# A change to a kernel

A Trainium2 kernel in raw Bass. Each change is traced through the code before it is run; then its result is given, and at the end why.

## The inputs

From the reference program:

~~~python
D_MODEL = 1024
BATCH = 1
SEQ = 256
DEPTH = 2
DEC_BATCH = 8
DEC_SEQ = 8
PAST_LEN = 2048
PAGE_SIZE = 128
HEAD_DIM = 64
N_HEADS = 8
N_KV_HEADS = 2
GROUP = N_HEADS // N_KV_HEADS
ATTN_DIM = N_HEADS * HEAD_DIM
KV_DIM = N_KV_HEADS * HEAD_DIM
WINDOW = 128
ATTN_SCALE = HEAD_DIM ** -0.5
CONV_DIM = 256
CONV_WIDTH = 3
N_MEM = 256
MEM_HEADS = 4
MEM_DIM = MEM_HEADS * HEAD_DIM
N_BRANCH = 3
IN_DIM = ATTN_DIM + 2 * KV_DIM + 3 * CONV_DIM + MEM_DIM + N_BRANCH * D_MODEL
D_FF = 2816
N_EXPERTS = 8
TOP_K = 2
N_DENSE = (DEPTH + 1) // 2
N_MOE = DEPTH // 2
ALPHA = (2 * DEPTH) ** 0.25
BETA = (8 * DEPTH) ** -0.25
LN_EPS = 1e-5
kernel_name = "hybrid_swa_sink_shortconv_memxattn_moe_deepnorm_step"
~~~

The reference program's inputs, by name, type and shape:

~~~text
x_prompt: float32 [1, 256, 1024]
x_sample: float32 [8, 8, 1024]
mem_prompt: float32 [1, 256, 1024]
cache_win_k: float32 [2, 8, 128, 2, 64]
cache_win_v: float32 [2, 8, 128, 2, 64]
cache_conv: float32 [2, 8, 2, 256]
cache_mem_k: float32 [2, 8, 256, 4, 64]
cache_mem_v: float32 [2, 8, 256, 4, 64]
w_in: float32 [2, 1024, 4864]
conv_w: float32 [2, 3, 256]
sink: float32 [2, 8]
p_attn: float32 [2, 512, 1024]
p_conv: float32 [2, 256, 1024]
p_mem: float32 [2, 256, 1024]
w_o: float32 [2, 1024, 1024]
w_mem_k: float32 [2, 1024, 256]
w_mem_v: float32 [2, 1024, 256]
ln1_g: float32 [2, 1024]
ln1_b: float32 [2, 1024]
ln2_g: float32 [2, 1024]
ln2_b: float32 [2, 1024]
ffn_w_gate: float32 [1, 1024, 2816]
ffn_w_up: float32 [1, 1024, 2816]
ffn_w_down: float32 [1, 2816, 1024]
router_w: float32 [1, 1024, 8]
router_b: float32 [1, 8]
exp_w_gate: float32 [1, 8, 1024, 2816]
exp_w_up: float32 [1, 8, 1024, 2816]
exp_w_down: float32 [1, 8, 2816, 1024]
~~~

## The kernel

This version passes the check below. Parts that the changes do not touch are left out, as marked.

~~~python
from contextlib import ExitStack
import concourse.bass as bass
from concourse import mybir
F32 = mybir.dt.float32
F32R = mybir.dt.float32r
BF16 = mybir.dt.bfloat16
I32 = mybir.dt.int32
U32 = mybir.dt.uint32
ALU = mybir.AluOpType
ACT = mybir.ActivationFunctionType
AX = mybir.AxisListType.X
P = 128
D = 1024
KD = D // P
# ... lines 15 to 18 left out
T = NP + NS
HD = 64
NEG = -1.0e30
SCALE = HD ** -0.5
# ... lines 23 to 36 left out
FIRST_COLUMNS = tuple(slice(256 * k0, 256 * k1) for k0, k1 in FIRST_PARTS)
# ... lines 38 to 61 left out
        at, width = HIDDEN[h]
# ... lines 63 to 90 left out
LAST_PARTS = ((slice(0, D),), (slice(0, 512), slice(512, D)))
# ... lines 92 to 117 left out
    after = {0: [], 1: [("event", "memk", 0, 0)], 3: []}
# ... lines 119 to 131 left out
        after[w].sort(key=lambda x: 3 if x[0] == "event" and x[1] != "probs" else order[x[0]])
# ... lines 133 to 164 left out
def columns(n):
    kind, _, i = STREAM[n]
    return slice(0, 256 * (DOWN_K[i % 3][1] - DOWN_K[i % 3][0]) if kind == "fd" else UNIT)
def build_trunk(nc, A, O):
    with ExitStack() as ctx:
# ... lines 170 to 185 left out
        def sem(name):
            return ctx.enter_context(nc.semaphore(name))
# ... lines 188 to 196 left out
        mean_of = take("mean_of", [P, P])
# ... lines 198 to 224 left out
        hbc = at("hbc", [P, 6, T], F32, place["at"] - 4 * KD * T)
        qT = take("qT", [P, 4, NP])
        qS = take("qS", [P, NB, 4, TS])
        qmT = take("qmT", [P, 2, NP])
        qm_diag = take("qm_diag", [P, 2, NB, 32])
        kvT = take("kvT", [P, 2, T])
        uext = take("uext", [P, 2, NP + 2 + NB * (TS + 2)])
        sc = take("sc", [P, 4, 256])
        pT = take("pT", [P, 2, 512])
        oah_at = place["at"]
        oah = take("oah", [P, 4, T], F32R)
        oal = take("oal", [P, 4, T], F32R)
        omh = take("omh", [P, 2, T], F32R)
        oml = take("oml", [P, 2, T], F32R)
        och = take("och", [P, 2, T], F32R)
        ocl = take("ocl", [P, 2, T], F32R)
        kvtok = take("kvtok", [P, 2, 3, P])
        kstage = take("kstage", [P, 4, 2, 256])
        otok = take("otok", [P, 256])
        mem_kT_at = place["at"]
        mem_kT = take("mem_kT", [P, 4, 2, 256])
        win_kT = at("win_kT", [P, NB, P], F32, mem_kT_at)
        win_v = at("win_v", [P, NB, P], F32, mem_kT_at + 4096)
        mem_v = take("mem_v", [P, 4, 2, 256])
        ustage = at("ustage", [16, 256], F32, mix_at + 4 * 14 * T)
        wstage = at("wstage", [P, NB, P], F32, place["at"] - 4 * 3 * 2048)
        xstage = at("xstage", [P, 3, D], F32, mix_at)
        mstage = at("mstage", [P, 2, D], F32, mix_at + 12288)
        mTh = at("mTh", [P, KD, NP], F32R, oah_at)
        mTl = at("mTl", [P, KD, NP], F32R, oah_at + 8192)
        mtok = at("mtok", [P, 2, 2, 256], F32, mix_at + 36864)
        vstage = at("vstage", [76, P], F32, mix_at + 40960)
        hTh = at("hTh", [P, 22, T], F32R, mix_at)
        hTl = at("hTl", [P, 22, T], F32R, mix_at + 4 * 22 * T)
        silu = at("silu", [P, 2, 2, T], F32, mix_at + 8 * 22 * T)
        hfull = at("hfull", [P, 2, 2, T], F32, mix_at + 8 * 22 * T + 16 * T)
        stats_at = (mix_at + 4 * KD * T, mix_at + 8 * 22 * T)
        stats = [at(f"stats{i}", [P, 6, T], F32, stats_at[i]) for i in range(2)]
# ... lines 263 to 269 stand in the diff
        vl = at("vl", [P, KD, TV], F32R, mix_at + 8 * KD * T + 4 * KD * TV)
        rscale = stats[0][:, S1, :]
        fold_mean, fold_sq, fold_dev, fold_rstd = (std[:, FOLD * i:FOLD * i + FOLD] for i in range(4))
        place["at"] = scratch_at
        rows_at = place["at"]
        xtokh = take("xtokh", [P, 2, D], F32R)
        xtokl = take("xtokl", [P, 2, D], F32R)
        xsam = take("xsam", [P, D], F32R)
        xel = take("xel", [P, KD, 2 * P], F32R)
        acc = take("acc", [P, 3, D])
        heh = take("heh", [P, 14, P], F32R)
        hel = take("hel", [P, 14, P], F32R)
        sil = take("sil", [P, 2, 512])
        ygh_at = place["at"]
        ygh = take("ygh", [P, 2, D], F32R)
        ygl = take("ygl", [P, 2, D], F32R)
        slot = take("slot", [P, 2, 3 * P], F32R)
        logit = take("logit", [P, 3, NE])
        top = take("top", [P, 3, 8])
        topi = take("topi", [P, 3, 8], U32)
        topf = take("topf", [P, 3, 8])
        pair = take("pair", [P, 3, 4])
        oh1 = take("oh1", [P, 3, NE])
        oh2 = take("oh2", [P, 3, NE])
        chosen = take("chosen", [P, 3, NE])
        posm = take("posm", [P, 3, NE])
        gates = take("gates", [P, 3, ROUNDS * NE + 2])
        pos = take("pos", [P, 3, ROUNDS * NE + 2])
        gs = take("gs", [P, 2])
        stat = take("stat", [P, 3, 4])
        total_i = take("total_i", [P, 1], I32)
        moe_end = place["at"]
        place["at"] = small_at
        chosenb = take("chosenb", [P, 3, NE], BF16)
        pcur = take("pcur", [P, 3, 2])
        gcur = take("gcur", [P, 3, 2])
        gsplit = take("gsplit", [P, 3, 2, 2], F32R)
        fix = small[:, 40:48].rearrange("p (q c) -> p q c", c=2)
        cnt = take("cnt", [P, 4])
        assert place["at"] <= small_at + 256
        ones = at("ones", [P, P], BF16, uout_at)
        rank_of = at("rank_of", [P, P], BF16, uout_at + 256)
        rank_sam = at("rank_sam", [64, P], BF16, uout_at + 512)
        rw = at("rw", [P, KD, NE], F32, uout_at + 768)
        place["at"] = moe_end
        yraw = [nc.alloc_sbuf_tensor_at(f"yraw{j}", [P, D], F32, offset=ygh_at + 4 * D * j) for j in range(2)]
        place_tmp, place_row, share = top[:, :, 0:2], top[:, :, 2:4], top[:, :, 4:6]
        place_idx, token_idx, rank_e, limit = topi[:, :, 0:2], topi[:, :, 2:4], chosen, cnt[:, 0:1]
        row_at = [rows_at + 4 * D * i for i in range(5)] + [rows_at]
        rows = [nc.alloc_sbuf_tensor_at(f"rows{i}", [P, D], F32, offset=o) for i, o in enumerate(row_at)]
        slots_in = [nc.alloc_sbuf_tensor_at(f"slots_in{j}", [P, D], F32, offset=rows_at + 4 * D * j) for j in range(2)]
        ybuf = nc.dram_tensor("ybuf", (ROUNDS * NE * P, D), F32).ap()
        xeh = at("xeh", [P, KD, 2 * P], F32R, x_at)
        onehot = at("onehot", [P, 3, 2, P], F32R, mean_of_at)
        logitT = at("logitT", [NE, T], F32, std_at)
        last_stats, last_mean = pos[:, 0, 0:12], pos[:, 1, 0:2]
        acch = at("acch", [P, 3, D], F32R, scratch_at)
        accl = at("accl", [P, 3, D], F32R, scratch_at + 4 * 3 * D)
        eye = at("eye", [P, P], F32R, mean_of_at)
        yout = at("yout", [P, 3, D], F32, scratch_at)
        junk = at("junk", [P, 3, D], F32, scratch_at + 4 * 3 * D)
        ext_at = end - 4 * UNIT * (RING_MOE - RING)
        ext_at -= ext_at % 64
        assert place["at"] <= ext_at, place["at"] - ext_at
        raw_moe = raw + [at(f"raw{s}", [P, UNIT], F32, ext_at + 4 * UNIT * (s - RING))
                         for s in range(RING, RING_MOE)]
        zeros = at("zeros", [P, UNIT], F32, mem_kT_at)
        gain = at("gain", [P, D], F32, ring_at + 4 * UNIT)
        shift = at("shift", [P, D], F32, ring_at + 4 * UNIT + 4 * D)
        low_moe = low + [at(f"low{s}", [P, UNIT], F32R, ext_at + 4 * UNIT * (s - RING))
                         for s in range(RING, RING_MOE)]
        ps = ctx.enter_context(nc.psum_tensor("ps", [P, 8, 512], F32))
# ... lines 342 to 349 stand in the diff
        ld = [sem(f"loaded{s}") for s in range(RING_MOE)]
        hi_done = sem("hi_done")
        lo_done = sem("lo_done")
        unit_done = sem("unit_done")
        zeroed = sem("zeroed")
        ld_x = [sem(f"ld_x{t}") for t in range(3)]
        ld_first = [sem(f"ld_first{h}") for h in range(3)]
        first_hi = sem("first_hi")
        first_lo = sem("first_lo")
        ld_mem = sem("ld_mem")
        ld_vec = sem("ld_vec")
        ld_const = sem("ld_const")
        const = sem("const")
        vconst = sem("vconst")
        start_tr = sem("start_tr")
        start_hi = sem("start_hi")
        start_lo = sem("start_lo")
        mem_cp = sem("mem_cp")
        mkT_tr = sem("mkT_tr")
        mkT_cp = sem("mkT_cp")
        out_mm = sem("out_mm")
        z_cp = sem("z_cp")
        conv_done = sem("conv_done")
        och_done = sem("och_done")
        ocl_done = sem("ocl_done")
        merge_done = sem("merge_done")
        mh_done = sem("mh_done")
        ml_done = sem("ml_done")
        sc_mm = sem("sc_mm")
        sc_cp = sem("sc_cp")
        exp_done = sem("exp_done")
        probs = sem("probs")
        tr_mm = sem("tr_mm")
        tr_cp = sem("tr_cp")
        pv_mm = sem("pv_mm")
        pvt_mm = sem("pvt_mm")
        pvt_cp = sem("pvt_cp")
        o_hi = sem("o_hi")
        o_lo = sem("o_lo")
        ulast_done = sem("ulast_done")
        ld_memk = sem("ld_memk")
        ld_memv = sem("ld_memv")
        ld_wink = sem("ld_wink")
        ld_winv = sem("ld_winv")
        ld_conv = sem("ld_conv")
        resid = sem("resid")
        first_mm = sem("first_mm")
        first_cp = sem("first_cp")
        shifted = sem("shifted")
        centered_late = sem("centered_late")
        x_full = sem("x_full")
        ahead = sem("ahead")
        summed = sem("summed")
        sq_summed = sem("sq_summed")
        mean_mm = sem("mean_mm")
        mean_cp = sem("mean_cp")
        var_done = sem("var_done")
        centered = sem("centered")
        squared = sem("squared")
        fold_mm = sem("fold_mm")
        var_mm = sem("var_mm")
        rstd_mm = sem("rstd_mm")
        std_done = sem("std_done")
        rstd_done = sem("rstd_done")
        normed = sem("normed")
        v_hi = sem("v_hi")
        v_lo = sem("v_lo")
        rscale_done = sem("rscale_done")
        fixed = sem("fixed")
        xh_done = sem("xh_done")
        x_new = sem("x_new")
        x_done = sem("x_done")
        xl_done = sem("xl_done")
        ff_silu = sem("ff_silu")
        ff_h = sem("ff_h")
        ff_hi = sem("ff_hi")
        ff_lo = sem("ff_lo")
        down_mm = sem("down_mm")
        rt_mm = sem("rt_mm")
        rt_bias = sem("rt_bias")
        rt_tr = sem("rt_tr")
        rt_diff = sem("rt_diff")
        rt_exp = sem("rt_exp")
        rt_sel = sem("rt_sel")
        rt_rank = sem("rt_rank")
        rt_total = sem("rt_total")
        xt_mm = sem("xt_mm")
        xt_hi = sem("xt_hi")
        xt_lo = sem("xt_lo")
        acc_cp = sem("acc_cp")
        oh_done = sem("oh_done")
        slot_mm = sem("slot_mm")
        slot_cp = sem("slot_cp")
        gath_mm = sem("gath_mm")
        xe_hi = sem("xe_hi")
        xe_lo = sem("xe_lo")
        e_silu = sem("e_silu")
        e_h = sem("e_h")
        e_tr = sem("e_tr")
        e_hi = sem("e_hi")
        e_lo = sem("e_lo")
        y_hi = sem("y_hi")
        y_lo = sem("y_lo")
        y_out = sem("y_out")
        y_stored = sem("y_stored")
        y_blank = sem("y_blank")
        placed = sem("placed")
        token_placed = sem("token_placed")
        x_stored = sem("x_stored")
        ld_slots = sem("ld_slots")
# ... lines 460 to 500 left out
        def attention_out(j):
# ... lines 502 to 510 left out
            if kind == "smem":
                for a in range(2):
                    for p in range(2):
                        h = slice(64 * a, 64 * a + 64)
# ... lines 515 to 519 left out
            for kv in range(2):
                h = slice(64 * kv, 64 * kv + 64)
# ... lines 522 to 548 left out
        def _(sp):
            def first_part(h):
                ks = slice(*FIRST_PARTS[h])
# ... lines 552 to 575 left out
            def expert(e):
                return slice(e, e + 1) if isinstance(e, int) else bass.ds(e, 1)
            def expert_unit(e, m):
                unit = EXPERT[m % NX]
                s = (m + MOE_FIRST) % RING_MOE
                if unit[0] == "d":
                    i = unit[1]
                    src = A["exp_w_down"][0][expert(e), 256 * i:256 * i + 256, :]
                    sp.dma_start(tiled(raw_moe[s], D), src.rearrange("o (k p) n -> p (o k) n", p=P)).then_inc(ld[s], 16)
# ... lines 585 to 588 left out
            def pair_of_experts(step, before=0, first=False, final=False):
# ... lines 590 to 594 left out
                for m in range(2, NPAIR if final else NPAIR + 2):
                    if m == NX and not final:
# ... lines 597 to 601 left out
                        for j in range(2):
                            load_slots(j, slice(256 + P * j, 256 + P * j + P) if first
                                       else bass.ds(before * 256 + (512 + P * j), P))
                    if m == NX + RING_MOE + 2 and not final:
                        sp.wait_ge(y_out, step * 2 + 2)
                        store(0, slice(0, P) if first else bass.ds(before * 256 + 256, P))
# ... lines 608 to 627 left out
            for buf, name in ((gain, "ln2_g"), (shift, "ln2_b")):
                sp.dma_start(buf[:, :], A[name][1:2, :].to_broadcast([P, D])).then_inc(ld_gb, 16)
# ... lines 630 to 636 left out
        def _(pool):
            steps = [0]
            def link(ins):
                steps[0] += 1
                ins.then_inc(pchain, 1)
                pool.wait_ge(pchain, steps[0])
# ... lines 643 to 645 left out
            pool.memset(mean_of[:, :], 1.0 / D).then_inc(const, 1)
# ... lines 647 to 685 left out
            def sums(L):
                st = stats[L % 2]
                for f in range(1, KD - 2):
# ... lines 689 to 694 left out
                    pool.tensor_tensor(st[:, S1, :], x[:, 0, :] if f == 1 else st[:, S1, :], x[:, f, :], ALU.add
                                       ).then_inc(summed, 1)
                    pool.wait_ge(squared, KD * L + f + 1)
                    pool.tensor_tensor(st[:, S2, :], st[:, SQ if f == 1 else S2, :], st[:, SQ + f % 2, :], ALU.add
                                       ).then_inc(sq_summed, 1)
            def centre(L):
                pool.wait_ge(mean_cp, L + 1)
                for f in POOL_TILES:
                    pool.tensor_tensor(x[:, f, :], x[:, f, :], stats[L % 2][:, MU, :], ALU.subtract).then_inc(centered, 1)
# ... lines 704 to 788 left out
        def _(act):
# ... lines 790 to 861 left out
            def exps(l, j):
# ... lines 863 to 871 left out
                for g in range(n):
                    src, scale = (sc, 1.0) if win else (ps_sc, SCALE)
                    last = act.activation(sc[:, g, 0:w], src[:, g, 0:w], ACT.Exp, bias=small[:, 8 + g:9 + g],
                                          scale=scale, accum_out=small[:, 16 + g:17 + g])
# ... lines 876 to 886 left out
            def z_copy(l, f):
                wait_out(act, l, ("z", f))
                src = ps[:, out_bank(l, OUT_NO[("z", f)]), 0:T]
                if 2 <= f < 6:
                    for a in range(2):
                        head = 2 * (f - 2) + a
                        kv, g = head // 4, head % 4
                        to, of = slice(64 * kv, 64 * kv + 64), slice(64 * a, 64 * a + 64)
# ... lines 895 to 900 left out
                elif f < 2:
# ... lines 902 to 904 left out
                    for a in range(2):
                        h = slice(64 * a, 64 * a + 64)
                        last = act.activation(qm_diag[h, p, :, (2 * p + a) * 8:(2 * p + a) * 8 + 8],
                                              src[h, NP:T].rearrange("p (b t) -> p b t", t=8), ACT.Copy)
                else:
                    g = (f - 14) % 8
                    if f >= 22:
                        act.wait_ge(merge_done, l * len(MERGES)
                                    + MERGE_NO[("pconv" if f < 30 else "pmem", g)] + 1)
                    last = act.activation(gate[:, g, :], src, ACT.Tanh, scale=0.5)
                last.then_inc(z_cp, 1)
            def first_mean(L):
                act.wait_ge(first_mm, L + 1)
                act.activation(stats[L % 2][:, SHIFT, :], ps[:, FIRST, 0:T], ACT.Copy, scale=4.0).then_inc(first_cp, 1)
            def square(L, f):
                if f < 2:
                    act.wait_ge(shifted, 2 * L + f + 1)
                else:
                    act.wait_ge(resid, KD * L + f + 1)
                    act.wait_ge(sq_summed, 5 * L + max(f - 2, 1))
                act.activation(stats[L % 2][:, SQ + f % 2, :], x[:, f, :], ACT.Square).then_inc(squared, 1)
            def v_columns():
                act.activation(vh[:, :, T:T + 1], vecs[:, 0:8].unsqueeze(2), ACT.Copy, scale=-1.0)
                act.activation(vh[:, :, T + 1:T + 2], vecs[:, 16:24].unsqueeze(2), ACT.Copy).then_inc(v_hi, 1)
            def v_high(f):
                act.wait_ge(shifted if f < 2 else resid, f + 1)
                act.activation(vh[:, f, 0:T], x[:, f, :], ACT.Copy, scale=vecs[:, f:f + 1]).then_inc(v_hi, 1)
            def layer_norm(L, split, vec):
                sq = sq_dense
                if L in (0, 2):
                    act.wait_ge(dma_mid, 16 * (4 + 20 * (L // 2 + 1)))
                act.activation(row_f[:, 2:3], eps[:, 0:1], ACT.Sqrt)
                square(L, KD - 2)
                if L == 0:
                    v_high(KD - 2)
                square(L, KD - 1)
                if L == 0:
                    v_high(KD - 1)
# ... lines 943 to 949 stand in the diff
                    act.activation(by_fold(rscale), rstd, ACT.Copy, scale=float(D)).then_inc(rscale_done, 1)
                def rounded(f):
                    act.wait_ge(x_full, (KD - 2) * L + f - 1)
                    act.activation(xh[:, f, :], x[:, f, :], ACT.Copy).then_inc(xh_done, 1)
                for f in range(KD):
                    act.wait_ge(normed, KD * L + f + 1)
                    g, b = vecs[:, vec + f:vec + f + 1], vecs[:, vec + 16 + f:vec + 17 + f]
                    out, done = (x, x_done) if not split else (xh, xh_done) if f < 2 else (x, x_full)
                    act.activation(out[:, f, :], sq[:, f, :], ACT.Identity, scale=g, bias=b).then_inc(done, 1)
                    if split and f >= 3:
                        rounded(f - 1)
                if split:
                    rounded(KD - 1)
            def mixer(l):
                units = layer_units(l)
                for i, u in enumerate(units):
                    n = UNIT_OF[u]
                    if n == 0:
                        for k in range(X_STARTS, len(START)):
                            start_part(k)
                    hi(n + AHEAD)
                    if u[0] == "z":
                        z_copy(l, 2 * u[2])
                        if i == BETWEEN_TILES:
                            o_copy(l, NJ - 1)
                        z_copy(l, 2 * u[2] + 1)
                        if i == BETWEEN_TILES:
                            continue
                        if u[2] == 9:
                            act.wait_ge(conv_done, l + 1)
                            act.activation(och[:, :, :], hbc[:, 4:6, :], ACT.Copy).then_inc(och_done, 1)
                    if l == 0 and i == 0:
                        continue
                    if l == 0 and i == 1:
                        memory()
                    for work in SLOTS.get(i, ()):
                        if work[0] == "pv" and JOBS[work[1]][0] == "smem":
                            by_token(l, work[1])
# ... lines 988 to 993 left out
                    if u[0] == "pattn":
                        for f in range(4 * u[2], 4 * u[2] + 4):
                            act.wait_ge(merge_done, l * len(MERGES) + MERGE_NO[("pattn", f)] + 1)
                            act.activation(xh[:, f, :], merged[:, f, :], ACT.Copy, scale=0.5).then_inc(mh_done, 1)
# ... lines 998 to 1041 left out
            def xtok_hi(k):
                t, half = k % 3, slice(512 * (k // 3), 512 * (k // 3) + 512)
# ... lines 1044 to 1048 left out
            def gathered(first, c, bank=7, scale=1.0 / ALPHA):
                act.wait_ge(gath_mm, first + (c + 1))
                act.activation(xeh[:, 2 * c:2 * c + 2, :], ps[:, bank, :].rearrange("p (f s) -> p f s", s=2 * P),
                               ACT.Copy, scale=scale).then_inc(xe_hi, 1)
# ... lines 1053 to 1068 left out
            def residual(k):
                half = slice(512 * (k // 3), 512 * (k // 3) + 512)
                act.wait_ge(xt_lo, k + 1)
                act.activation(acc[:, k % 3, half], ps[:, XT_BANK[k], :], ACT.Copy, scale=ALPHA).then_inc(acc_cp, 1)
# ... lines 1073 to 1086 left out
            def pair_of_experts(step, before=0, first=False, final=False):
                act.activation(row_f[:, 3:4], eps[:, 0:1], ACT.Silu)
                for m in range(NPAIR):
# ... lines 1090 to 1107 left out
                    if n == NX - 1 and final:
                        act.wait_ge(y_stored, before * 32 + 16 * (j + 1))
                        act.wait_ge(slot_cp, 3)
                        for i, h in enumerate(LAST_PARTS[j]):
# ... lines 1112 to 1115 left out
                            act.activation(ygh[:, j, h], ps[:, 0:2, :].rearrange("p b n -> p (b n)")[:, h], ACT.Copy,
                                           scale=gs[:, j:j + 1]).then_inc(y_hi, 1)
# ... lines 1118 to 1132 left out
            def deviation(t):
# ... lines 1134 to 1137 left out
                act.activation(stat[:, t, 3:4], stat[:, t, 2:3], ACT.Sqrt, scale=1.0 / D, bias=eps[:, 0:1]).then_inc(sdev_done, 1)
# ... lines 1139 to 1144 left out
        def _(dve):
            links = [0]
            def link(ins):
                links[0] += 1
                ins.then_inc(chain, 1)
                dve.wait_ge(chain, links[0])
# ... lines 1151 to 1285 left out
                    dve.scalar_tensor_tensor(merged[:, f, :], gate[:, f, :], 1.0, out,
                                             ALU.add, ALU.mult).then_inc(merge_done, 1)
                else:
                    link(dve.scalar_tensor_tensor(gate[:, f, :], gate[:, f, :], 1.0, out, ALU.add, ALU.mult))
                    dve.tensor_tensor(merged[:, f, :], merged[:, f, :], gate[:, f, :], ALU.add).then_inc(merge_done, 1)
            def merged_lo(l, f):
                dve.wait_ge(mh_done, KD * l + f + 1)
                dve.scalar_tensor_tensor(xl[:, f, :], merged[:, f, :], 0.5, xh[:, f, :].bitcast(F32),
                                         ALU.mult, ALU.subtract).then_inc(ml_done, 1)
            def shift_first(L):
                dve.wait_ge(first_cp, L + 1)
                for f in range(2):
                    dve.tensor_tensor(x[:, f, :], x[:, f, :], stats[L % 2][:, SHIFT, :], ALU.subtract).then_inc(shifted, 1)
            def centre_late(L, f):
                if f == KD - 1:
                    dve.wait_ge(squared, KD * L + KD)
                dve.tensor_tensor(x[:, f, :], x[:, f, :], stats[L % 2][:, MU, :], ALU.subtract).then_inc(centered_late, 1)
            def shift_ahead(L, f):
                dve.scalar_tensor_tensor(x[:, f, :], x[:, f, :], ALPHA, stats[L % 2][:, SHIFT, :], ALU.mult, ALU.subtract
                                         ).then_inc(ahead, 1)
            def add_out(L, f, out):
                if f < 2:
                    dve.scalar_tensor_tensor(x[:, f, :], x[:, f, :], ALPHA, out, ALU.mult, ALU.add).then_inc(resid, 1)
                else:
                    dve.wait_ge(ahead, 6 * L + f - 1)
                    dve.tensor_tensor(x[:, f, :], x[:, f, :], out, ALU.add).then_inc(resid, 1)
            def residual(l, f):
                wait_out(dve, l, ("wo", f))
                add_out(2 * l, f, ps[:, out_bank(l, OUT_NO[("wo", f)]), 0:T])
            def v_low_columns():
                dve.wait_ge(v_hi, 1)
                dve.scalar_tensor_tensor(vl[:, :, T:T + 1], vecs[:, 0:8].unsqueeze(2), -1.0,
                                         vh[:, :, T:T + 1].bitcast(F32), ALU.mult, ALU.subtract)
                dve.tensor_tensor(vl[:, :, T + 1:T + 2], vecs[:, 16:24].unsqueeze(2),
                                  vh[:, :, T + 1:T + 2].bitcast(F32), ALU.subtract).then_inc(v_lo, 1)
            def v_low(f):
                dve.wait_ge(v_hi, f + 2)
                dve.scalar_tensor_tensor(vl[:, f, 0:T], x[:, f, :], vecs[:, f:f + 1], vh[:, f, 0:T].bitcast(F32),
                                         ALU.mult, ALU.subtract).then_inc(v_lo, 1)
            def layer_norm(L, vec):
                dve.wait_ge(fold_mm, L + 1)
                link(dve.tensor_copy(fold_mean, ps[:, FOLD_MEAN, 0:FOLD]))
                link(dve.tensor_tensor(fold_sq, fold_mean, fold_mean, ALU.mult))
                dve.wait_ge(var_mm, L + 1)
                dve.tensor_tensor(fold_dev, ps[:, FOLD_SQ, 0:FOLD], fold_sq, ALU.subtract).then_inc(var_done, 1)
                dve.wait_ge(std_done, L + 1)
                dve.reciprocal(fold_rstd, fold_dev).then_inc(rstd_done, 1)
                dve.wait_ge(mean_cp, L + 1)
                centre_late(L, OWN_TILES[0])
                dve.wait_ge(rscale_done if L == 0 else rstd_mm, L + 1)
                sq = sq_dense
                def normal(f):
                    if f in POOL_TILES:
                        dve.wait_ge(centered, len(POOL_TILES) * L + POOL_TILES.index(f) + 1)
                    else:
                        dve.wait_ge(centered_late, len(OWN_TILES) * L + OWN_TILES.index(f) + 1)
                    if L == 0:
                        dve.tensor_tensor(sq[:, f, :], x[:, f, :], rscale, ALU.mult).then_inc(normed, 1)
                        return
                    dve.scalar_tensor_tensor(by_fold(sq[:, f, :]), by_fold(x[:, f, :]), float(D), rstd, ALU.mult, ALU.mult
                                             ).then_inc(normed, 1)
                def low_part(f):
                    if f < 2:
                        dve.wait_ge(x_new, 2 * L + f + 1)
                    dve.wait_ge(xh_done, KD * L + f + 1)
                    dve.tensor_tensor(xl[:, f, :], x[:, f, :], xh[:, f, :].bitcast(F32), ALU.subtract).then_inc(xl_done, 1)
                for f in range(KD):
                    normal(f)
                    if 2 <= f < 2 + len(OWN_TILES) - 1:
                        centre_late(L, OWN_TILES[f - 1])
                    if vec is None:
                        continue
                    if f == 2:
                        low_part(1)
                    if f == 2 and L == 0:
                        v_low(KD - 1)
                    if f >= 4:
                        low_part(f - 2)
                    if f == 5 and L == 0:
                        lo(UNIT_OF[("fg", 0, 0)] + AHEAD)
                    if f < 2:
                        dve.wait_ge(normed, KD * L + f + 1)
                        dve.scalar_tensor_tensor(x[:, f, :], sq[:, f, :], vecs[:, vec + f:vec + f + 1],
# ... lines 1369 to 1444 left out
            def first_hidden():
                dve.wait_ge(unit_done, UNIT_OF[("fu", 0, 0)] + 1)
                link(dve.tensor_copy(fix, ps[:, 0:4, T:TV]))
                for q, t in enumerate((silu[:, 0, 0, :], silu[:, 0, 1, :], hfull[:, 0, 0, :], hfull[:, 0, 1, :])):
                    link(dve.scalar_tensor_tensor(t, stats[0][:, MU, :], fix[:, q, 0:1], ps[:, q, 0:T], ALU.mult, ALU.add))
# ... lines 1450 to 1492 left out
            def xtok_lo(k):
                t, half = k % 3, slice(512 * (k // 3), 512 * (k // 3) + 512)
# ... lines 1495 to 1538 left out
            def tokens_lo(first, c, bank=7, scale=1.0 / ALPHA):
                dve.wait_ge(xe_hi, first + (c + 1))
                dve.scalar_tensor_tensor(xel[:, 2 * c:2 * c + 2, :], ps[:, bank, :].rearrange("p (f s) -> p f s", s=2 * P), scale,
# ... lines 1542 to 1551 left out
            def rounds():
                link(dve.tensor_scalar(cnt[:, 1:2], cnt[:, 0:1], 128.0, float(PAIRS), ALU.is_gt, ALU.mult))
                link(dve.tensor_scalar(cnt[:, 2:3], cnt[:, 0:1], 256.0, float(PAIRS), ALU.is_gt, ALU.mult))
                link(dve.tensor_tensor(cnt[:, 3:4], cnt[:, 1:2], cnt[:, 2:3], ALU.add))
                link(dve.tensor_scalar(cnt[:, 3:4], cnt[:, 3:4], float(PAIRS - 3), None, ALU.add))
# ... lines 1557 to 1599 left out
            def hidden_lo(at, h):
                tiles = HIDDEN[h][1] // P
                to = slice(HID_TILE[h], HID_TILE[h] + tiles)
# ... lines 1603 to 1667 left out
            def minus_mean(t):
                dve.wait_ge(sum_done, t)
                dve.tensor_scalar(stat[:, t, 1:2], stat[:, t, 0:1], -1.0 / D, None, ALU.mult).then_inc(mean_done, 1)
# ... lines 1671 to 1695 left out
        def _(pe):
# ... lines 1697 to 1717 left out
            def memory():
                pe.wait_ge(start_lo, len(START))
                for n, u in enumerate(MEM_UNITS):
# ... lines 1721 to 1723 left out
                    for t in range(2):
                        for k in range(KD):
                            c = slice(256 * k, 256 * k + 256)
                            tok = slice(128 * t, 128 * t + 128)
# ... lines 1728 to 1791 left out
            def scores(l, j):
# ... lines 1793 to 1803 left out
                elif kind == "pmem":
                    pe.wait_ge(mkT_cp, 2)
                    for s in (0, 2, 1, 3):
                        h = SEGMENT_HEADS[s]
                        r = slice(64 * (h % 2), 64 * (h % 2) + 64)
                        last = pe.matmul(ps_sc[:, s, :], qmT[r, h // 2, 128 * idx:128 * idx + 128],
                                         mkT[r, l, h // 2, :], start=True, stop=True)
                elif kind == "pwin":
                    n, gp = idx
                    for g in range(2):
                        for kv in range(2):
                            r = slice(64 * kv, 64 * kv + 64)
                            last = pe.matmul(ps_sc[:, 2 * kv + g, 0:128 * (n + 1)], qT[r, 2 * gp + g, 128 * n:128 * n + 128],
                                             kvT[r, 0, 0:128 * (n + 1)], start=True, stop=True)
                else:
                    pe.wait_ge(tr_cp, l * N_EVENTS + EVENT_NO[("wink", 0, 0)] + 1)
                    for kv in range(2):
                        r = slice(64 * kv, 64 * kv + 64)
# ... lines 1822 to 1858 left out
                    pe.wait_ge(ld_winv, 16 * (l + 1))
                    pe.matmul(ps[:, 3, :], kvtok[0:64, 1, 2, :], pT[0:64, 1, :], start=True, stop=False)
                    out = ps[:, 3, :].rearrange("p (v c) -> p v c", c=256)
                    cached = pT[:, 0, :].rearrange("p (v c) -> p v c", c=256)
                    for b in range(NB):
                        last = pe.matmul(out[:, :, 32 * b:32 * b + 32], win_v[:, b, :], cached[:, :, 32 * b:32 * b + 32],
                                         start=False, stop=b == NB - 1)
                last.then_inc(pv_mm, 1)
            def turn_values(l, j):
                pe.wait_ge(pvt_cp, 2 * l + JOBS[j][1] + 1)
                for p in range(2):
                    last = pe.transpose(ps[:, 3, 256 + 128 * p:256 + 128 * p + 128], otok[:, 128 * p:128 * p + 128], ident[:, :])
                last.then_inc(pv_mm, 1)
            def free_bank(l, q):
                if q < 3:
                    return
                if q in MEM_BORROWS:
                    pe.wait_ge(tr_cp, l * N_EVENTS + EVENT_NO[BEFORE_MEM] + 1)
                    return
                kind, f = OUTS[q - 5 if q in MEM_LAST else q - 3]
                if kind == "z":
                    pe.wait_ge(z_cp, l * 38 + f + 1)
                elif kind == "wo":
                    pe.wait_ge(resid, 16 * l + f + 1)
                else:
                    pe.wait_ge(merge_done, l * len(MERGES) + MERGE_NO[(kind, f)] + 1)
            def mean_tile(out, tile, first, last):
                return pe.matmul(out, mean_of[:, :], tile, start=first, stop=last)
            def first_mean(L):
                pe.wait_ge(resid, KD * L + 2)
                for f in range(2):
                    last = mean_tile(ps[:, FIRST, 0:T], x[:, f, :], f == 0, f == 1)
                last.then_inc(first_mm, 1)
            def fold_tile(bank, tile, first, last):
                for g in range(4):
                    done = pe.matmul(ps[32 * g:32 * g + 32, bank, 0:FOLD], mean_of[:, 0:32], tile[:, FOLD * g:FOLD * g + FOLD],
                                     start=first, stop=last)
                return done
# ... lines 1897 to 1910 stand in the diff
                pe.wait_ge(resid, KD * L + KD)
# ... lines 1912 to 1926 stand in the diff
                    last = pe.matmul(rstd[:, g, :], mean_of[r, :], fold_rstd[r, :],
                                     start=True, stop=True)
                last.then_inc(rstd_mm, 1)
            def first_two_units(n):
                parts = [weights(n), weights(n + 1)]
                for k in range(KD):
                    pe.wait_ge(xl_done, KD + k + 1)
                    for q in range(4):
                        wh, wl = parts[q // 2]
                        c = slice(256 * k + 128 * (q % 2), 256 * k + 128 * (q % 2) + 128)
                        if k == 0 and q < 3:
                            free_bank(1, q)
                        last = product(ps[:, out_bank(1, q), 0:T], wh[:, c], wl[:, c], xh[:, k, :], xl[:, k, :],
                                       k == 0, k == KD - 1)
                        if k == KD - 1:
                            last.then_inc(unit_done if q % 2 else out_mm, 1)
            def mixer(l):
                for i, u in enumerate(layer_units(l)):
                    n = UNIT_OF[u]
                    if n == 0:
                        pe.wait_ge(first_lo, 1)
                        wh, wl = high[0], low[0]
                    else:
                        wh, wl = weights(n)
                    if u[0] in ("z", "wo"):
                        tiles, kn, width = [(u[0], 2 * u[2]), (u[0], 2 * u[2] + 1)], KD, 256
                        ah, al = xh, xl
                    elif u[0] == "pattn":
                        tiles, kn, width = [("pattn", 4 * u[2] + f) for f in range(4)], 4, 512
                        ah, al = oah, oal
                        pe.wait_ge(o_lo, l * NJ + NJ)
                    else:
                        tiles, kn, width = [(u[0], f) for f in range(KD)], 2, D
                        ah, al = (och, ocl) if u[0] == "pconv" else (omh, oml)
                        if u[0] == "pconv":
                            pe.wait_ge(ocl_done, l + 1)
                        else:
                            pe.wait_ge(o_lo, l * NJ + 4)
# ... lines 1965 to 1969 left out
                    if side_by_side:
                        qs = [OUT_NO[tile] for tile in tiles]
                        for k in range(KD):
# ... lines 1973 to 1980 left out
                            for m in range(2):
                                if k == 0:
                                    free_bank(l, qs[m])
                                c = slice(256 * k + 128 * m, 256 * k + 128 * m + 128)
# ... lines 1985 to 1988 left out
                    for m, tile in enumerate(() if side_by_side else tiles):
                        q = OUT_NO[tile]
                        free_bank(l, q)
                        for k in range(kn):
                            if u == ("wo", l, 3) and m == 1 and k == KD - 1:
                                first_sums(2 * l)
                            c = slice(width * k + 128 * m, width * k + 128 * m + 128)
                            last = product(ps[:, out_bank(l, q), 0:T], wh[:, c], wl[:, c],
                                           ah[:, k, :], al[:, k, :], k == 0, k == kn - 1)
                        if m < len(tiles) - 1:
                            last.then_inc(out_mm, 1)
                        if m == 0 and i == BETWEEN_TILES:
                            values(l, NJ - 1)
                        if m == 0 and u == ("wo", l, 1):
                            first_mean(2 * l)
                    if l == 0 or i > 1:
                        last.then_inc(unit_done, 1)
                    if l == 0 and i == 0:
                        pe.wait_ge(ld_mem, 2 * 16)
                        for k in range(X_STARTS, len(START)):
                            start_part(k)
                        continue
                    if l == 0 and i == 1:
                        memory()
                    for work in SLOTS.get(i, ()) if i != BETWEEN_TILES else ():
                        if work[0] == "pv":
                            values(l, work[1])
                        elif work[0] == "turn":
                            turn_values(l, work[1])
                        elif work[0] == "event":
                            event(l, work[1:])
                        else:
                            scores(l, work[1])
            pe.wait_ge(const, CONSTS)
            def first_hidden(k, q):
                wh, wl = parts[q // 2]
                c = slice(256 * k + 128 * (q % 2), 256 * k + 128 * (q % 2) + 128)
                return product(ps[:, q, 0:TV], wh[:, c], wl[:, c], vh[:, k, :], vl[:, k, :], k == 0, k == KD - 1)
            mixer(0)
            parts = [weights(UNIT_OF[(kind, 0, 0)]) for kind in ("fg", "fu")]
            pe.wait_ge(resid, KD - 1)
            pe.wait_ge(v_lo, 2)
            first_hidden(0, 0)
            first_hidden(0, 2)
# ... lines 2033 to 2038 stand in the diff
                    last = first_hidden(k, q)
                    if k == 1 and q == 1:
                        spread(0)
                    if k == KD - 1 and q % 2 == 1:
                        last.then_inc(unit_done, 1)
            for i in range(1, NBLK):
                for half, kind in enumerate(("fg", "fu")):
                    n = UNIT_OF[(kind, 0, i)]
                    wh, wl = weights(n)
                    if i >= 2 and half == 0:
                        pe.wait_ge(ff_h, i - 1)
                    order = [(m, k) for m in range(2) for k in range(KD)]
                    for m, k in order:
                        if i == 1 and half == 0 and m == 0:
                            pe.wait_ge(xl_done, k + 1)
                        c = slice(256 * k + 128 * m, 256 * k + 128 * m + 128)
                        last = product(ps[:, 4 * (i % 2) + 2 * half + m, 0:T], wh[:, c], wl[:, c],
                                       xh[:, k, :], xl[:, k, :], k == 0, k == KD - 1)
                    last.then_inc(unit_done, 1)
            for i in range(NDOWN):
                n = UNIT_OF[("fd", 0, i)]
                wh, wl = weights(n)
                p, (k0, k1) = i // 3, DOWN_K[i % 3]
                pe.wait_ge(ff_lo, k1 // 2)
                if i % 3 == 0 and p in (0, 2):
                    pe.wait_ge(ff_h, NBLK - 1 if p == 0 else NBLK)
                for f in (2 * p, 2 * p + 1):
                    if f == KD - 1 and k1 == KF:
                        first_sums(1)
                    for k in range(k0, k1):
                        c = slice(256 * (k - k0) + 128 * (f % 2), 256 * (k - k0) + 128 * (f % 2) + 128)
                        last = product(ps[:, DOWN_BANK[f], 0:T], wh[:, c], wl[:, c], hTh[:, k, :], hTl[:, k, :],
                                       k == 0, k == KF - 1)
                    if f % 2 == 0 and k1 == KF:
                        last.then_inc(down_mm, 1)
                    if i == 3 and f % 2 == 0:
                        first_mean(1)
# ... lines 2076 to 2089 left out
            def token_major(k):
                t0, tn = TILES[k % 3]
                for f in range(4):
                    last = turn(XT_BANK[k], slice(P * f, P * f + P), x[:, 4 * (k // 3) + f, t0:t0 + tn], tn, ident[:, :])
# ... lines 2094 to 2096 left out
            for t, (t0, tn) in enumerate(TILES):
                last = turn(1, slice(NE * t, NE * t + NE), logitT[:, t0:t0 + tn], tn, ident[0:NE, 0:NE])
# ... lines 2099 to 2113 left out
            def gather(c, bank):
                for f in range(2):
                    cols = slice(P * (2 * c + f), P * (2 * c + f) + P)
# ... lines 2117 to 2140 left out
            def scatter(out, g, j, last):
                half = slice(512 * (g % 2), 512 * (g % 2) + 512)
# ... lines 2143 to 2152 left out
            def pair_of_experts(step, before=0, first=False, final=False):
                for m in range(NPAIR):
# ... lines 2155 to 2159 left out
                    if unit[0] == "d":
# ... lines 2161 to 2169 left out
                        for k, half in ((0, 0), (1, 0), (0, 1), (1, 1)) if by_halves else ((0, 0), (0, 1), (1, 0), (1, 1)):
                            tile = HID_TILE[h] + 2 * (i % 2) + k
                            c = slice(D * k + 512 * half, D * k + 512 * half + 512)
# ... lines 2173 to 2178 left out
                    else:
# ... lines 2180 to 2183 left out
                        for k in range(k0, k0 + nk):
                            if j == 0 and n < 4 and k % 2 == 0:
                                pe.wait_ge(xe_lo, step * 4 + (k // 2 + 1))
                            for h in halves_of(unit):
                                wide = HIDDEN[h][1]
                                c = slice(width * (k - k0) + HIDDEN[h][0] - col, width * (k - k0) + HIDDEN[h][0] - col + wide)
                                out = ps[:, (2 if kind == "g" else 4) + h % 2, 0:wide]
                                slots = slice(P * j, P * j + P)
# ... lines 2192 to 2230 left out
            def sum_tile(t):
                pe.wait_ge(acc_lo, t + 1)
                for g in (2 * t, 2 * t + 1):
                    half = slice(512 * (g % 2), 512 * (g % 2) + 512)
# ... lines 2235 to 2277 left out
~~~

## The check

Each version is built for the chip and then run in the instruction-level simulator with its race detector on. The run must end, and the outputs must be finite and agree with the reference within bounds. A version can fail by a data race, a semaphore race, a deadlock, NaN or inf, wrong values, a read of memory that it has not written, or a refusal by the build. The simulator fills memory that was never written with NaN and refuses most reads of bytes that still belong to an earlier tile.

## Change 1, to the kernel above

~~~diff
--- before.py
+++ after.py
@@ -263,7 +263,7 @@
         S1, S2, SQ, SHIFT, MU = 0, 1, 2, 4, 5
         POOL_TILES = (1, 2, 3, 4)
         OWN_TILES = (0, 5, 6, 7)
-        KEEP_BUSY = 2
+        KEEP_BUSY = 1
         FOLD = T // 4
         TV = T + 2
         vh = at("vh", [P, KD, TV], F32R, mix_at + 8 * KD * T)
@@ -342,8 +342,8 @@
         ps_sc = ps[:, 4:6, :].rearrange("p b (s w) -> p (b s) w", w=256)
         ps_tr = ps[:, 6:8, :]
         FIRST, BUSY, FOLD_SQ, FOLD_MEAN = 4, 5, 6, 7
-        MEAN = (ps[:, BUSY, FOLD:FOLD + T], ps[:, 0, 0:T], ps[:, 3, 0:T])
         rstd = ps[:, 4:8, 0:FOLD]
+        mean = ps[:, 4:8, FOLD:2 * FOLD]
         def by_fold(tile):
             return tile.rearrange("p (g c) -> p g c", c=FOLD)
         DOWN_BANK = (4, 5, 6, 7, 0, 1, 2, 3)
@@ -943,7 +943,7 @@
                 act.wait_ge(var_done, L + 1)
                 act.activation(fold_dev, fold_dev, ACT.Sqrt, bias=eps[:, 0:1]).then_inc(std_done, 1)
                 act.wait_ge(mean_mm, L + 1)
-                act.activation(stats[L % 2][:, MU, :], MEAN[L], ACT.Copy).then_inc(mean_cp, 1)
+                act.activation(by_fold(stats[L % 2][:, MU, :]), mean, ACT.Copy, scale=float(D)).then_inc(mean_cp, 1)
                 if L == 0:
                     hi(UNIT_OF[("fg", 0, 0)] + AHEAD)
                     act.wait_ge(rstd_mm, 1)
@@ -1897,14 +1897,12 @@
             def first_sums(L):
                 st = stats[L % 2]
                 pe.wait_ge(summed, 5 * L + 5)
-                mean_tile(MEAN[L], st[:, S1, :], True, False)
                 fold_tile(FOLD_MEAN, st[:, S1, :], True, False)
                 pe.wait_ge(sq_summed, 5 * L + 5)
                 fold_tile(FOLD_SQ, st[:, S2, :], True, False)
             def last_sums(L):
                 st = stats[L % 2]
                 pe.wait_ge(resid, KD * L + KD - 1)
-                mean_tile(MEAN[L], x[:, KD - 2, :], False, False)
                 fold_tile(FOLD_MEAN, x[:, KD - 2, :], False, False)
                 pe.wait_ge(squared, KD * L + KD - 1)
                 fold_tile(FOLD_SQ, st[:, SQ + KD % 2, :], False, False)
@@ -1912,15 +1910,21 @@
                 fold_tile(FOLD_MEAN, x[:, KD - 1, :], False, True).then_inc(fold_mm, 1)
                 pe.wait_ge(squared, KD * L + KD)
                 fold_tile(FOLD_SQ, st[:, SQ + (KD - 1) % 2, :], False, True).then_inc(var_mm, 1)
-                mean_tile(MEAN[L], x[:, KD - 1, :], False, True).then_inc(mean_mm, 1)
             def layer_norm(L):
                 last_sums(L)
                 for k in range(KEEP_BUSY):
                     mean_tile(ps[:, BUSY, 0:T], stats[L % 2][:, S1, :], True, True)
+                spread_mean(L)
                 spread(L)
+            def spread_mean(L):
+                pe.wait_ge(var_done, L + 1)
+                for g in range(4):
+                    r = slice(32 * g, 32 * g + 1)
+                    last = pe.matmul(mean[:, g, :], mean_of[r, :], fold_mean[r, :],
+                                     start=True, stop=True)
+                last.then_inc(mean_mm, 1)
             def spread(L):
-                if L == 0:
-                    pe.wait_ge(mean_cp, 1)
+                pe.wait_ge(mean_cp, L + 1)
                 pe.wait_ge(rstd_done, L + 1)
                 for g in range(4):
                     r = slice(32 * g, 32 * g + 1)
@@ -2033,6 +2037,7 @@
             last_sums(0)
             first_hidden(0, 3)
             first_hidden(0, 1)
+            spread_mean(0)
             for k in range(1, KD):
                 pe.wait_ge(v_lo, k + 2)
                 for q in range(4):
~~~

### Trace

**Step 1. Hunks in order.**
- `KEEP_BUSY` goes from 2 to 1, so one fewer dummy matmul into bank 5.
- `MEAN` (banks 5, 0, 3) is removed. `mean = ps[:, 4:8, FOLD:2 * FOLD]` is added beside `rstd = ps[:, 4:8, 0:FOLD]`.
- The ACT copy into `stats[L % 2][:, MU, :]` now reads `mean` and writes through `by_fold`, with `scale=float(D)`.
- `first_sums` and `last_sums` lose three `mean_tile(MEAN[L], ...)` calls, including the one that incremented `mean_mm`.
- `spread_mean` is new. It waits `var_done`, issues four matmuls from `fold_mean`, and increments `mean_mm`.
- `spread` waits `mean_cp` at L+1 for every L.
- `spread_mean(0)` is inserted after `first_hidden(0, 1)`.

**Step 2. Shapes.** T = 256 + 64 = 320, so FOLD = 80. `mean` covers columns 80 to 160 of banks 4 to 7, bytes 320 to 640 of each 2 KiB bank, shape [128, 4, 80]. `by_fold` on 320 contiguous columns gives [128, 4, 80]. The shapes match, and each matmul output stays in one bank. ACT may read PSUM and write SBUF.

**Step 3. Arithmetic.** `fold_tile` for g writes partitions 32g to 32g+31 with (1/1024) times the partition sum for tokens 80g to 80g+79. `fold_mean` copies that to `std[:, 0:80]`. In `spread_mean`, g = 0 uses row 0 and g = 3 uses row 96. Contraction is over one row, so the output on all 128 partitions is `fold_mean / 1024`. Scale 1024 restores it, both factors being powers of two. The token order is 80g + c, which is `by_fold`'s order. Does the fold sum hold everything the old sum held? `S1` covers tiles 0 to 5 (the loop is f = 1 to 5, with x[0] at f = 1); then come x[6] and x[7]. It is the same set.

**Step 4. Operand legality.** `mean_of[r, :]` and `fold_mean[r, :]` start on the same partition, 32g, a row-tile boundary. `fold_mean` and `fold_rstd` are slices of the same `std`, and the unchanged matmul in `spread` pairs `mean_of[r, :]` with `fold_rstd[r, :]`. Dtype and start are those of an accepted form, with only columns differing. The declaration of `std` is left out.

**Step 5. Is fold_mean written before PE reads it?** DVE runs `link(dve.tensor_copy(fold_mean, ...))`, which waits for its own completion. Only later does `fold_dev` increment `var_done`. `pe.wait_ge(var_done, L + 1)` therefore covers it. Overwriting at the next L needs `fold_mm` at L+2, produced by PE after `spread_mean(L)`; matmuls complete in program order per the Trainium skill's TensorE page, so the earlier read is over. ACT's Sqrt touches columns 160 to 240 and the reciprocal writes 240 to 320, both apart from 0 to 80.

**Step 6. Banks 6 and 7 hold the fold sums; can spread_mean write there early?** DVE reads bank 7 in the linked copy and bank 6 in the `fold_dev` instruction, whose completion raises `var_done`. Both reads precede the new writes. Clearing written-bits there harms no open group: both fold groups ended at `fold_mm` and `var_mm`.

**Step 7. ACT read against PE and DVE.** ACT waits `mean_mm` at L+1, reads banks 4 to 7, and raises `mean_cp`. The next PE writes there are in `spread`, which now waits `mean_cp` at L+1. Without that wait L = 1 and 2 would collide by bank; it is present. Between `var_done` and `mean_cp`, DVE does only `reciprocal` in SBUF, then `dve.wait_ge(mean_cp, L + 1)`. No reader collides.

**Step 8. Other tenants of banks 4 and 5.** `FIRST` is bank 4, read by ACT before `first_cp`. `first_sums` waits `sq_summed` 5L+5, which needs `squared`, hence `shifted`, hence `first_cp`. Bank 5 takes the dummy matmul first, on the same engine in order, and nobody reads it. Down-projection results in these banks are read by the residual adds; `last_sums` waits `resid` KD·L+KD (8, 16, 24) before its end, closing those reads.

**Step 9. L = 0 run by hand.** PE issues first_hidden (0,0) and (0,2), `last_sums(0)`, (0,3), (0,1), then waits `var_done` 1. Open accumulation groups sit in banks 0 to 3, while `spread_mean` uses 4 to 7. DVE: `fold_mm` 1, `var_mm` 1, `var_done` 1. ACT: Sqrt, `std_done` 1, wait `mean_mm` 1. PE supplies `mean_mm`. ACT raises `mean_cp` 1 and proceeds to `hi(...)` and `rstd_mm`. PE goes on to k = 1, waits `v_lo` 3, and calls `spread(0)` at q = 1. Could `v_lo` 3 need something later? Only `v_low(KD - 1)` is printed after `mean_cp`; the calls of earlier tiles are left out, but `mean_cp` does not depend on anything past k = 0. Since `spread_mean(0)` precedes the k loop, no cycle is added.

**Step 10. L = 1 and 2.** `layer_norm`: sums, one dummy, wait `var_done` 2 or 3, four matmuls, `mean_mm` 2 or 3, wait `mean_cp`, wait `rstd_done`, four matmuls. Each semaphore rises once per L: one `last.then_inc(mean_mm, 1)` per call, `spread_mean(0)` standing for L = 0. The chain is acyclic. The calls for L = 1 and 2 are in left-out lines.

**Step 11. Orders lost with the removed matmuls.** The old `mean_mm` followed every `last_sums` read of x, and released centring in place. Is that still held? `mean_mm` now follows `last_sums` on PE too, and `var_done` follows `var_mm`. Squares of x precede `mean_cp` on ACT, and tile 7 has `dve.wait_ge(squared, KD * L + KD)`. `rscale` overwrites `S1` only after `rstd_mm` 1, past the fold reads. At L = 0, `v_low(KD - 1)` at f = 2 precedes centring of tile 7 at f = 4.

**Step 12. Later reuse.** FFN block 1 writes banks 4 to 7 only after `xl_done`, which lies beyond `normed` and so beyond `rscale_done` and ACT's mean read. For L = 1 and 2, DVE reads `rstd` after `rstd_mm`, by when ACT's mean read has ended.

**Step 13. Weighing.** No fault was found. The riskiest new access is the write of `mean` into banks 6 and 7, which hold the fold sums, closed by `pe.wait_ge(var_done, L + 1)`; next is ACT's read ahead of `spread`, closed by `pe.wait_ge(mean_cp, L + 1)`. Left-out lines leave slight doubt. The forecast is a pass.

Verdict before the run: it passes the check (chance of passing: 93 in 100).

### Result

The version passed the check. It also gave the right result on a Trainium2 chip.

## Why change 1 passed

A near version failed with a data race:

~~~text
PsumBankConflict: PSUM bank conflict (core 0): PE WRITE(ps) and the earlier PE WRITE(ps) both use PSUM bank 5, partitions 0-31, and nothing orders them: the earlier instruction is PE instruction #1819 and engine PE is only synchronized with PE instructions through #1808. PSUM collision: two Tensor Engine matmuls from different row tiles (stationary operands at SBUF partitions 0 and 32, tiling mode 32x128) write the same PSUM bank quadrant (partitions 0-127 and 0-127) without ordering. The PE array runs different row tiles of one tiling mode concurrently; on trn2 this is NRT error 1004 (PSUM_COLLISION) at 4 or more fp32 columns per matmul and silently wrong sums at 1-2 columns.
[cut]
~~~

From that version to this one (the hunks that bear on the fault; 3 others are left out):

~~~diff
--- before.py
+++ after.py
@@ -343,6 +343,6 @@
         ps_tr = ps[:, 6:8, :]
         FIRST, BUSY, FOLD_SQ, FOLD_MEAN = 4, 5, 6, 7
-        MEAN = (ps[:, BUSY, FOLD:FOLD + T], ps[:, 0, 0:T], ps[:, 3, 0:T])
         rstd = ps[:, 4:8, 0:FOLD]
+        mean = ps[:, 4:8, FOLD:2 * FOLD]
         def by_fold(tile):
             return tile.rearrange("p (g c) -> p g c", c=FOLD)
@@ -945,5 +944,5 @@
                 act.activation(fold_dev, fold_dev, ACT.Sqrt, bias=eps[:, 0:1]).then_inc(std_done, 1)
                 act.wait_ge(mean_mm, L + 1)
-                act.activation(stats[L % 2][:, MU, :], MEAN[L], ACT.Copy, scale=float(D)).then_inc(mean_cp, 1)
+                act.activation(by_fold(stats[L % 2][:, MU, :]), mean, ACT.Copy, scale=float(D)).then_inc(mean_cp, 1)
                 if L == 0:
                     hi(UNIT_OF[("fg", 0, 0)] + AHEAD)
@@ -1915,18 +1913,17 @@
             def layer_norm(L):
                 last_sums(L)
-                spread_mean(L)
                 for k in range(KEEP_BUSY):
                     mean_tile(ps[:, BUSY, 0:T], stats[L % 2][:, S1, :], True, True)
+                spread_mean(L)
                 spread(L)
             def spread_mean(L):
-                pe.wait_ge(mean_folded, L + 1)
+                pe.wait_ge(var_done, L + 1)
                 for g in range(4):
                     r = slice(32 * g, 32 * g + 1)
-                    last = pe.matmul(by_fold(MEAN[L])[:, g, :], mean_of[r, :], fold_mean[r, :],
+                    last = pe.matmul(mean[:, g, :], mean_of[r, :], fold_mean[r, :],
                                      start=True, stop=True)
                 last.then_inc(mean_mm, 1)
             def spread(L):
-                if L == 0:
-                    pe.wait_ge(mean_cp, 1)
+                pe.wait_ge(mean_cp, L + 1)
                 pe.wait_ge(rstd_done, L + 1)
                 for g in range(4):
~~~

The riskiest place is `spread_mean`. Its four matmuls contract over one row each, at SBUF partitions 0, 32, 64 and 96, so they are four row tiles that the PE array may run at once. PE program order does not separate them. The rule comes from the PSUM page and from the message: different row tiles must not write one bank at the same time.

`mean = ps[:, 4:8, FOLD:2 * FOLD]` sends g to bank 4+g, so the four writes hit banks 4, 5, 6 and 7. `rstd = ps[:, 4:8, 0:FOLD]` uses the same pairing of row tile and bank.

The near version wrote `by_fold(MEAN[L])[:, g, :]`. `MEAN[0]` is columns 80 to 400 of bank 5, so all four row tiles wrote one bank. The message names bank 5 and stationary partitions 0 and 32, which are g = 0 and g = 1.

Spreading over banks 6 and 7 puts the writes where DVE reads the fold sums. `pe.wait_ge(var_done, L + 1)` replaces the wait on `mean_folded` and covers both reads. `pe.wait_ge(mean_cp, L + 1)` keeps the `spread` writes off the ACT read of all four banks. No run is shown of this bank layout with either wait missing.

The trace in hindsight. The forecast was right. Steps 5 to 7 decided it by tying `var_done` and `mean_cp` to the reads of banks 4 to 7. The gap is in steps 2 and 4: one saw that "each matmul output stays in one bank", the other noted "a row-tile boundary", but neither asked whether two row tiles share a bank. That is the risk the near run exposed. Step 10 called the chain acyclic, which is true but does not make this check.

Steps 4, 9 and 10 rested partly on left-out lines: the declaration of `std`, the earlier `v_low` calls, and the calls for L = 1 and 2. The pass settles that these give no build refusal, deadlock or race in the simulator; the chip gave the right result.

To carry over. When one-row or 32-row matmuls at different SBUF start partitions are added, list the PSUM bank that each row tile writes. Two row tiles of one tiling mode that write the same partition quadrants need separate banks, an ordering wait or an explicit drain, since PE issue order does not keep them apart.
